# A change to a kernel

A Trainium2 kernel in Tile. Each change is traced through the code before it is run; then its result is given, and at the end why.

## The inputs

From the reference program:

~~~python
D_MODEL = 1024
BATCH = 1
SEQ = 512
DEPTH = 1
HEAD_DIM = 64
DIL_GROUPS = ((128, 1), (512, 4), (2048, 16))
DIL_HEADS = 4
DIL_WIDTH = len(DIL_GROUPS) * DIL_HEADS * HEAD_DIM
DIL_OUT = DIL_HEADS * HEAD_DIM
SWA_Q_HEADS = 16
SWA_KV_HEADS = 2
SWA_REP = SWA_Q_HEADS // SWA_KV_HEADS
SWA_WINDOW = 128
SWA_Q_WIDTH = SWA_Q_HEADS * HEAD_DIM
SWA_KV_WIDTH = SWA_KV_HEADS * HEAD_DIM
N_ALIBI_HEADS = SWA_Q_HEADS + len(DIL_GROUPS) * DIL_HEADS
ATTN_BLOCK = 128
SPLIT_SIZES = (DIL_WIDTH, DIL_WIDTH, DIL_WIDTH, SWA_Q_WIDTH, SWA_KV_WIDTH, SWA_KV_WIDTH, D_MODEL, D_MODEL)
SPLIT_POINTS = tuple(sum(SPLIT_SIZES[:i + 1]) for i in range(len(SPLIT_SIZES) - 1))
IN_COLS = sum(SPLIT_SIZES)
N_EXPERTS = 32
TOP_K = 4
D_FF = 1024
SWIGLU_LIMIT = 7.0
SWIGLU_ALPHA = 1.702
MOE_BLOCK = 128
LN_EPS = 1e-5
DEEPNORM_ALPHA = (2 * DEPTH) ** 0.25
DEEPNORM_BETA = (8 * DEPTH) ** -0.25
NEG_INF = -1e30
kernel_name = "hybrid_dilated_swa_sink_moe_deepnorm"
def setup_inputs(seed: int = 0) -> dict:
    key = jax.random.key(seed)
    ks = jax.random.split(key, 20)
    f32 = jnp.float32
    beta = DEEPNORM_BETA
    col_scale = jnp.concatenate([
        jnp.ones((2 * DIL_WIDTH,), f32), jnp.full((DIL_WIDTH,), beta, f32),
        jnp.ones((SWA_Q_WIDTH + SWA_KV_WIDTH,), f32), jnp.full((SWA_KV_WIDTH,), beta, f32),
        jnp.ones((2 * D_MODEL,), f32)])
    nrm = lambda k, shape: jax.random.normal(k, shape, f32)
    return {
        "x": nrm(ks[0], (BATCH, SEQ, D_MODEL)),
        "w_in": nrm(ks[1], (DEPTH, D_MODEL, IN_COLS)) * (D_MODEL ** -0.5) * col_scale,
        "sinks": 0.5 * nrm(ks[2], (DEPTH, SWA_Q_HEADS)),
        "w_proj_a": nrm(ks[3], (DEPTH, DIL_OUT, D_MODEL)) * (DIL_OUT ** -0.5),
        "w_proj_b": nrm(ks[4], (DEPTH, SWA_Q_WIDTH, D_MODEL)) * (SWA_Q_WIDTH ** -0.5),
        "w_out": nrm(ks[5], (DEPTH, D_MODEL, D_MODEL)) * (D_MODEL ** -0.5) * beta,
        "ln1_g": 1.0 + 0.05 * nrm(ks[6], (DEPTH, D_MODEL)),
        "ln1_b": 0.02 * nrm(ks[7], (DEPTH, D_MODEL)),
        "router_w": nrm(ks[8], (DEPTH, D_MODEL, N_EXPERTS)) * (D_MODEL ** -0.5),
        "router_b": 0.01 * nrm(ks[9], (DEPTH, N_EXPERTS)),
        "w_gate": nrm(ks[10], (DEPTH, N_EXPERTS, D_MODEL, D_FF)) * (D_MODEL ** -0.5),
        "b_gate": 0.02 * nrm(ks[11], (DEPTH, N_EXPERTS, D_FF)),
        "w_up": nrm(ks[12], (DEPTH, N_EXPERTS, D_MODEL, D_FF)) * (D_MODEL ** -0.5),
        "b_up": 0.02 * nrm(ks[13], (DEPTH, N_EXPERTS, D_FF)),
        "w_down": nrm(ks[14], (DEPTH, N_EXPERTS, D_FF, D_MODEL)) * (D_FF ** -0.5) * beta,
        "b_down": 0.02 * nrm(ks[15], (DEPTH, N_EXPERTS, D_MODEL)),
        "ln2_g": 1.0 + 0.05 * nrm(ks[16], (DEPTH, D_MODEL)),
        "ln2_b": 0.02 * nrm(ks[17], (DEPTH, D_MODEL)),
    }
def setup_inputs(seed=0):
    import zlib
    import numpy as np
    out = dict(_drawn_inputs(seed))
    spreads = {}
    factors = {'sinks': 5.587,
     'router_b': 2.882,
     'b_gate': 8.0,
     'b_up': 8.0,
     'b_down': 6.411,
     'ln2_b': 2.881}
    for name, (base, spread) in spreads.items():
        noise = np.random.default_rng([zlib.crc32(name.encode()), seed]).standard_normal(out[name].shape)
        drawn = base * np.exp(spread * noise) if base else spread * noise
        out[name] = __import__('jax').numpy.asarray(drawn.astype(out[name].dtype))
    for name, factor in factors.items():
        out[name] = (out[name] * factor).astype(out[name].dtype)
    return out
~~~

## The kernel

This version passes the check below.

~~~python
import math
import numpy as np
import concourse.bass as bass
import concourse.tile as tile
from concourse import mybir
F32 = mybir.dt.float32
F32R = mybir.dt.float32r
BF16 = mybir.dt.bfloat16
U32 = mybir.dt.uint32
I32 = mybir.dt.int32
AF = mybir.ActivationFunctionType
ALU = mybir.AluOpType
AX = mybir.AxisListType
PSUM = bass.MemoryType.PSUM
DRAM = bass.MemoryType.DRAM
P = 128
S = 512
D = 1024
KT = D // P
NE = 32
R = 96
NT = S // P
NB_MAX = -(-S // R)
ALPHA = 2.0 ** 0.25
EPS = 1e-5
BIG = 1e34
SLOPES = [float(np.exp2(np.float32(-8.0) * np.float32(h) / np.float32(28))) for h in range(1, 29)]
C_ID, C_U, C_IOTA, C_COL = 0, 128, 256, 384
C_W = 400
M_DIL, M_SWA, M_D4, M_D16 = 0, 384, 768, 896
M_W = 1024
def decoder_kernel(tc, d, dbg=None):
    nc = tc.nc
    V, A, G, T = nc.vector, nc.scalar, nc.gpsimd, nc.tensor
    dbg = dbg or {}
    def mm(out, lhsT, rhs, start, stop, pos=None):
        if pos is None:
            T.matmul(out, lhsT, rhs, start=start, stop=stop)
        else:
            T.matmul(out, lhsT, rhs, start=start, stop=stop, tile_position=pos)
    cst = tc.alloc_tile_pool(name="cst", bufs=1, side="left")
    C = cst.tile([P, C_W], F32, name="C")
    nc.scalar.dma_start(C, d["consts"])
    ident = C[:, C_ID:C_ID + P]
    ring_a = tc.alloc_tile_pool(name="ring_a", bufs=3, side="left")
    ring = [ring_a, None]
    spl = tc.alloc_tile_pool(name="spl", bufs=3, side="left")
    n_ring = [0]
    def load_chunk(src, n, name):
        pool = ring[0]
        if ring[1] is not None and n_ring[0] % 12 >= 3:
            pool = ring[1]
        n_ring[0] += 1
        t = pool.tile([P, 2048], F32, name=name, tag="w")
        nc.sync.dma_start(t[:, :n], src)
        return t
    def split(src, n, name):
        wh = spl.tile([P, 1024], F32R, name="wh" + name, tag="wh")
        wl = spl.tile([P, 1024], F32R, name="wl" + name, tag="wl")
        A.copy(wh[:, :n], src)
        V.tensor_tensor(wl[:, :n], src, wh[:, :n], op=ALU.subtract)
        return wh, wl
    psA = tc.alloc_tile_pool(name="psA", bufs=2, space=PSUM)
    psS = tc.alloc_tile_pool(name="psS", bufs=3, space=PSUM)
    psT = tc.alloc_tile_pool(name="psT", bufs=2, space=PSUM)
    psO = tc.alloc_tile_pool(name="psO", bufs=1, space=PSUM)
    p_out = tc.alloc_tile_pool(name="p_out", bufs=1, side="right")
    p_x = tc.alloc_tile_pool(name="p_x", bufs=1, side="right")
    p_att = tc.alloc_tile_pool(name="p_att", bufs=1, side="right")
    oT_h = [p_out.tile([P, S], F32R, name=f"oTh{c}") for c in range(10)]
    oT_l = [p_out.tile([P, S], F32R, name=f"oTl{c}") for c in range(10)]
    xh = [p_x.tile([P, 2, S], F32R, name=f"xh{k}") for k in range(4)]
    xl = [p_x.tile([P, 2, S], F32R, name=f"xl{k}") for k in range(4)]
    for c in range(4):
        xc = load_chunk(d["xT"][c], 1024, f"x{c}")
        x3 = xc[:, :1024].rearrange("p (k s) -> p k s", k=2)
        A.copy(xh[c], x3)
        V.tensor_tensor(xl[c], x3, xh[c], op=ALU.subtract)
    def xs(part, k):
        return (xh if part == 0 else xl)[k // 2][:, k % 2, :]
    masks = p_att.tile([P, M_W], F32, name="masks")
    nc.scalar.dma_start(masks, d["masks"])
    sink_bc = p_att.tile([P, 16], F32, name="sink_bc")
    nc.scalar.dma_start(sink_bc, d["sinks"].partition_broadcast(P))
    nsink = p_att.tile([P, 16], F32, name="nsink")
    V.tensor_scalar(nsink, sink_bc, -1.0, None, op0=ALU.mult)
    COMBOS = ((0, 0), (1, 0), (0, 1))
    def proj_tile(halves, col, ps):
        n = 0
        for hf in range(2):
            for kk in range(4):
                k = hf * 4 + kk
                for xp, wp in COMBOS:
                    w = halves[hf][wp].rearrange("p (k c) -> p k c", k=4)[:, kk, col * P:(col + 1) * P]
                    mm(ps, w, xs(xp, k), n == 0, n == 23)
                    n += 1
    def w_in_chunk(i):
        ch = load_chunk(d["w_in"][i], 2048, f"win{i}")
        return [split(ch[:, hf * 1024:(hf + 1) * 1024], 1024, f"in{i}_{hf}") for hf in range(2)]
    def qk_tile(halves, col, scale, name):
        ps = psA.tile([P, S], F32, name="ps" + name, tag="acc")
        proj_tile(halves, col, ps)
        t = p_att.tile([P, S], F32, name=name, tag="qk", bufs=10)
        A.mul(t, ps, scale)
        return t
    def tok_ap(row, g, j):
        if g == 0:
            return row[:, j * P:(j + 1) * P]
        return row.rearrange("p (i r) -> p r i", r=4)[:, j, :]
    vdil = [p_att.tile([P, NT, 256], F32, name=f"vd{g}") for g in range(3)]
    def dil_values(g):
        halves = w_in_chunk(3 + g)
        for t in range(NT):
            ps = psA.tile([P, S], F32, name=f"psv{g}_{t}", tag="acc")
            n = 0
            for hf in range(2):
                for kk in range(4):
                    for xp, wp in COMBOS:
                        w = halves[hf][wp].rearrange("p (k c) -> p k c", k=4)[:, kk, :]
                        mm(ps[:, :256], tok_ap(xs(xp, hf * 4 + kk), g, t), w, n == 0, n == 23)
                        n += 1
            A.copy(vdil[g][:, t, :], ps[:, :256])
    DBLK = [(0, j, kb) for j in range(NT) for kb in (j - 1, j) if kb >= 0]
    DBLK += [(1, j, j) for j in range(NT)] + [(2, j, j) for j in range(NT)]
    def pcol(g, j, kb):
        if g == 0:
            return j * 256 + (kb - j + 1) * 128
        return 1024 + (g - 1) * 512 + j * 128
    def evac_out(ps, c):
        A.copy(oT_h[c], ps)
        V.tensor_tensor(oT_l[c], ps, oT_h[c], op=ALU.subtract)
    def dil_pair(p, qk):
        st = [p_att.tile([P, NT, 4], F32, name=f"dst{p}{g}", tag=f"dst{g}", bufs=2) for g in range(3)]
        probs = [p_att.tile([P, 2048], F32, name=f"pd{p}_{hh}", tag="probs", bufs=2) for hh in range(2)]
        for hh in range(2):
            h = 2 * p + hh
            hs = slice(64 * hh, 64 * hh + 64)
            pr = probs[hh]
            for g in range(3):
                q, k = qk[g]
                sl = SLOPES[16 + 4 * g + h]
                banks = ((0, 1), (2, 3)) if g == 0 else ((0, 1, 2, 3),)
                for js in banks:
                    ps = psS.tile([P, S], F32, name=f"sd{p}{hh}{g}{js[0]}", tag="s")
                    if g == 0:
                        for n, j in enumerate(js):
                            lo = max(j - 1, 0) * P
                            w = (j + 1) * P - lo
                            c0 = n * 256 + 256 - w
                            mm(ps[:, c0:c0 + w], q[hs, j * P:(j + 1) * P], k[hs, lo:lo + w], True, True,
                               (64 * hh, 0))
                        if js[0] == 0:
                            V.scalar_tensor_tensor(pr[:, 128:512], masks[:, M_DIL:M_DIL + 384], sl,
                                                   ps[:, 128:512], op0=ALU.mult, op1=ALU.add)
                            V.tensor_reduce(st[0][:, 0, hh:hh + 1], pr[:, 128:256], axis=AX.X, op=ALU.max, negate=True)
                            V.tensor_reduce(st[0][:, 1, hh:hh + 1], pr[:, 256:512], axis=AX.X, op=ALU.max, negate=True)
                        else:
                            dst = pr[:, 512:1024].rearrange("p (b k) -> p b k", b=2)
                            V.scalar_tensor_tensor(
                                dst, masks[:, None, M_DIL + 128:M_DIL + 384].broadcast_to([P, 2, 256]), sl,
                                ps.rearrange("p (b k) -> p b k", b=2), op0=ALU.mult, op1=ALU.add)
                            V.tensor_reduce(st[0][:, 2:4, hh], dst, axis=AX.X, op=ALU.max, negate=True)
                    else:
                        for j in js:
                            mm(ps[:, j * P:(j + 1) * P], tok_ap(q[hs, :], g, j), tok_ap(k[hs, :], g, j), True, True,
                               (64 * hh, 0))
                        m0 = M_D4 if g == 1 else M_D16
                        c0 = 1024 + (g - 1) * 512
                        dst = pr[:, c0:c0 + 512].rearrange("p (b k) -> p b k", b=4)
                        V.scalar_tensor_tensor(
                            dst, masks[:, None, m0:m0 + P].broadcast_to([P, 4, P]), sl,
                            ps.rearrange("p (b k) -> p b k", b=4), op0=ALU.mult, op1=ALU.add)
                        V.tensor_reduce(st[g][:, :, hh], dst, axis=AX.X, op=ALU.max, negate=True)
                    for j in js:
                        kb0 = max(j - 1, 0) if g == 0 else j
                        c0, c1 = pcol(g, j, kb0), pcol(g, j, j) + P
                        A.activation(pr[:, c0:c1], pr[:, c0:c1], AF.Exp, bias=st[g][:, j, hh:hh + 1],
                                     accum_out=st[g][:, j, 2 + hh:3 + hh])
        def reordered(src, n, to_dilated, name):
            ps = psO.tile([P, S], F32, name=f"rr{name}{p}", tag="o")
            for j in range(NT):
                T.transpose(tok_ap(ps[:n, :], 0 if to_dilated else 1, j), src[:, j, :], ident)
            row = p_att.tile([4, S], F32, name=f"row{name}{p}", tag="row")
            V.tensor_copy(row[:n], ps[:n, :])
            ps = psO.tile([P, S], F32, name=f"rc{name}{p}", tag="o")
            for j in range(NT):
                T.transpose(ps[:, j * n:(j + 1) * n], tok_ap(row[:n, :], 1 if to_dilated else 0, j), ident[:n, :n])
            return ps
        s0 = reordered(st[0], 4, True, "s")
        st0 = p_att.tile([P, NT, 4], F32, name=f"st0{p}", tag="st0")
        V.tensor_copy(st0, s0[:, :16].rearrange("p (j c) -> p j c", j=NT))
        sts = [st0, st[1], st[2]]
        z = p_att.tile([P, NT, 2], F32, name=f"z{p}", tag="z")
        tmp = p_att.tile([P, NT, 2], F32, name=f"ztmp{p}", tag="ztmp")
        fw = [p_att.tile([P, NT, 2], F32, name=f"fw{p}{g}", tag=f"fw{g}") for g in range(3)]
        V.tensor_tensor(z, sts[0][:, :, 0:2], sts[1][:, :, 0:2], op=ALU.min)
        V.tensor_tensor(z, z, sts[2][:, :, 0:2], op=ALU.min)
        for g in range(3):
            V.tensor_tensor(fw[g], z, sts[g][:, :, 0:2], op=ALU.subtract)
            A.activation(fw[g], fw[g], AF.Exp)
        V.tensor_tensor(z, fw[0], sts[0][:, :, 2:4], op=ALU.mult)
        for g in (1, 2):
            V.tensor_tensor(tmp, fw[g], sts[g][:, :, 2:4], op=ALU.mult)
            V.tensor_tensor(z, z, tmp, op=ALU.add)
        V.reciprocal(z, z)
        for g in range(3):
            V.tensor_tensor(fw[g], fw[g], z, op=ALU.mult)
        f0 = reordered(fw[0], 2, False, "f")
        V.tensor_copy(fw[0], f0[:, :8].rearrange("p (j c) -> p j c", j=NT))
        po = psO.tile([P, S], F32, name=f"po{p}", tag="o")
        for hh in range(2):
            pr = probs[hh]
            for g in range(3):
                for j in range(NT):
                    kb0 = max(j - 1, 0) if g == 0 else j
                    c0, c1 = pcol(g, j, kb0), pcol(g, j, j) + P
                    V.tensor_scalar(pr[:, c0:c1], pr[:, c0:c1], fw[g][:, j, hh:hh + 1], None, op0=ALU.mult)
            for b0 in range(0, 15, 4):
                blks = DBLK[b0:b0 + 4]
                pt = psT.tile([P, S], F32, name=f"ptp{p}{hh}{b0}", tag="t")
                for n, (g, j, kb) in enumerate(blks):
                    c0 = pcol(g, j, kb)
                    T.transpose(pt[:, n * P:(n + 1) * P], pr[:, c0:c0 + P], ident)
                pts = p_att.tile([P, S], F32, name=f"pts{p}{hh}{b0}", tag="pts", bufs=3)
                A.copy(pts[:, :len(blks) * P], pt[:, :len(blks) * P])
                for n, (g, j, kb) in enumerate(blks):
                    mm(tok_ap(po[64 * hh:64 * hh + 64, :], g, j),
                       vdil[g][:, kb, (2 * p + hh) * 64:(2 * p + hh) * 64 + 64],
                       pts[:, n * P:(n + 1) * P], b0 + n == 0, b0 + n == 14, (0, 64 * hh))
        evac_out(po, p)
    def dil_qk(p, base):
        qk = []
        for g in range(3):
            halves = w_in_chunk(base + g)
            qk.append((qk_tile(halves, 0, 0.125, f"q{p}{g}"), qk_tile(halves, 1, 1.0, f"k{p}{g}")))
        return qk
    qk0 = dil_qk(0, 0)
    for g in range(3):
        dil_values(g)
    dil_pair(0, qk0)
    qk1 = dil_qk(1, 6)
    dil_pair(1, qk1)
    halves = w_in_chunk(9)
    kb_t = qk_tile(halves, 0, 1.0, "kswa")
    vT = qk_tile(halves, 1, 1.0, "vTswa")
    vps = psT.tile([P, S], F32, name="vps", tag="t")
    for t in range(NT):
        T.transpose(vps[:, t * P:(t + 1) * P], vT[:, t * P:(t + 1) * P], ident)
    vswa = p_att.tile([P, NT, P], F32, name="vswa")
    A.copy(vswa, vps.rearrange("p (t c) -> p t c", t=NT))
    def swa_pair(i, q):
        nm = p_att.tile([P, 2, NT], F32, name=f"snm{i}", tag="snm", bufs=2)
        den = p_att.tile([P, 2, NT], F32, name=f"sden{i}", tag="sden", bufs=2)
        es = p_att.tile([P, 2, NT], F32, name=f"ses{i}", tag="ses", bufs=2)
        pr = p_att.tile([P, 2048], F32, name=f"pb{i}", tag="probs", bufs=2)
        pr4 = pr.rearrange("p (h j k) -> p h j k", h=2, j=NT)
        for js in ((0, 1), (2, 3)):
            banks = [psS.tile([P, S], F32, name=f"ss{i}{js[0]}{hh}", tag="s") for hh in range(2)]
            for n, j in enumerate(js):
                lo = max(j - 1, 0) * P
                w = (j + 1) * P - lo
                c0 = n * 256 + 256 - w
                for hh in range(2):
                    hs = slice(64 * hh, 64 * hh + 64)
                    mm(banks[hh][:, c0:c0 + w], q[hs, j * P:(j + 1) * P], kb_t[hs, lo:lo + w], True, True,
                       (64 * hh, 0))
            for hh in range(2):
                sl = SLOPES[i + 8 * hh]
                if js[0] == 0:
                    flat = pr[:, hh * 1024 + 128:hh * 1024 + 512]
                    V.scalar_tensor_tensor(flat, masks[:, M_SWA:M_SWA + 384], sl, banks[hh][:, 128:512],
                                           op0=ALU.mult, op1=ALU.add)
                    V.tensor_reduce(nm[:, hh, 0:1], flat[:, 0:128], axis=AX.X, op=ALU.max, negate=True)
                    V.tensor_reduce(nm[:, hh, 1:2], flat[:, 128:384], axis=AX.X, op=ALU.max, negate=True)
                else:
                    V.scalar_tensor_tensor(
                        pr4[:, hh, 2:4, :], masks[:, None, M_SWA + 128:M_SWA + 384].broadcast_to([P, 2, 256]), sl,
                        banks[hh].rearrange("p (b k) -> p b k", b=2), op0=ALU.mult, op1=ALU.add)
                    V.tensor_reduce(nm[:, hh, 2:4], pr4[:, hh, 2:4, :], axis=AX.X, op=ALU.max, negate=True)
                V.tensor_scalar(nm[:, hh, js[0]:js[0] + 2], nm[:, hh, js[0]:js[0] + 2],
                                nsink[:, i + 8 * hh:i + 8 * hh + 1], None, op0=ALU.min)
                for j in js:
                    k0 = 128 if j == 0 else 0
                    A.activation(pr4[:, hh, j, k0:], pr4[:, hh, j, k0:], AF.Exp, bias=nm[:, hh, j:j + 1],
                                 accum_out=den[:, hh, j:j + 1])
        for hh in range(2):
            A.activation(es[:, hh, :], nm[:, hh, :], AF.Exp, bias=sink_bc[:, i + 8 * hh:i + 8 * hh + 1])
        V.tensor_tensor(den, den, es, op=ALU.add)
        V.reciprocal(den, den)
        po = psO.tile([P, S], F32, name=f"pob{i}", tag="o")
        for j in range(NT):
            kbs = [j] if j == 0 else [j - 1, j]
            w = P * len(kbs)
            for hh in range(2):
                V.tensor_scalar(pr4[:, hh, j, 256 - w:], pr4[:, hh, j, 256 - w:], den[:, hh, j:j + 1], None,
                                op0=ALU.mult)
            pt = psT.tile([P, S], F32, name=f"ptb{i}{j}", tag="t")
            n = 0
            for hh in range(2):
                for kb in kbs:
                    c0 = 128 + (kb - j) * 128
                    T.transpose(pt[:, n * P:(n + 1) * P], pr4[:, hh, j, c0:c0 + P], ident)
                    n += 1
            pts = p_att.tile([P, S], F32, name=f"ptsb{i}{j}", tag="pts", bufs=3)
            A.copy(pts[:, :n * P], pt[:, :n * P])
            n = 0
            for hh in range(2):
                for kb in kbs:
                    mm(po[64 * hh:64 * hh + 64, j * P:(j + 1) * P], vswa[:, kb, 64 * hh:64 * hh + 64],
                       pts[:, n * P:(n + 1) * P], kb == kbs[0], kb == j, (0, 64 * hh))
                    n += 1
        evac_out(po, 2 + i)
    for c in range(4):
        halves = w_in_chunk(10 + c)
        qa = qk_tile(halves, 0, 0.125, f"qs{2 * c}")
        qb = qk_tile(halves, 1, 0.125, f"qs{2 * c + 1}")
        swa_pair(2 * c, qa)
        swa_pair(2 * c + 1, qb)
    p_att.release()
    if "oT" in dbg:
        for c in range(10):
            nc.sync.dma_start(dbg["oT"][0, c], oT_h[c].bitcast(F32))
            nc.sync.dma_start(dbg["oT"][1, c], oT_l[c].bitcast(F32))
    rt = tc.alloc_tile_pool(name="rt", bufs=1, side="left")
    mg = tc.alloc_tile_pool(name="mg", bufs=1, side="left")
    mh = [mg.tile([P, S], F32R, name=f"mh{c}") for c in range(KT)]
    ml = [mg.tile([P, S], F32R, name=f"ml{c}") for c in range(KT)]
    p_gate = tc.alloc_tile_pool(name="p_gate", bufs=2, side="right")
    for dt in range(KT):
        halves = w_in_chunk(14 + dt)
        sg = []
        for n in range(2):
            ps = psA.tile([P, S], F32, name=f"psg{dt}{n}", tag="acc")
            proj_tile(halves, n, ps)
            s = p_gate.tile([P, S], F32, name=f"sg{dt}{n}", tag=f"sg{n}")
            A.activation(s, ps, AF.Sigmoid)
            sg.append(s)
        ch = load_chunk(d["w_proj"][dt], 1280, f"wpj{dt}")
        parts = [split(ch[:, hf * 640:(hf + 1) * 640], 640, f"pj{dt}_{hf}") for hf in range(2)]
        for n, cs in enumerate((range(0, 2), range(2, 10))):
            ps = psS.tile([P, S], F32, name=f"psp{dt}{n}", tag="s")
            for c in cs:
                for xp, wp in COMBOS:
                    w = parts[c // 5][wp][:, (c % 5) * P:(c % 5 + 1) * P]
                    mm(ps, w, (oT_h if xp == 0 else oT_l)[c], c == cs[0] and (xp, wp) == (0, 0),
                       c == cs[-1] and (xp, wp) == (0, 1))
            V.tensor_tensor(sg[n], sg[n], ps, op=ALU.mult)
        V.tensor_tensor(sg[0], sg[0], sg[1], op=ALU.add)
        A.copy(mh[dt], sg[0])
        V.tensor_tensor(ml[dt], sg[0], mh[dt], op=ALU.subtract)
    p_gate.release()
    p_x.release()
    p_out.release()
    ring_b = tc.alloc_tile_pool(name="ring_b", bufs=9, side="right")
    ring[1] = ring_b
    n_ring[0] = 0
    dpool = tc.alloc_tile_pool(name="dp", bufs=1, space=DRAM)
    y_dram = dpool.tile([S, D], F32, name="y_dram")
    acc_dram = dpool.tile([S + P, D], F32, name="acc_dram")
    p_ln = tc.alloc_tile_pool(name="p_ln", bufs=1, side="left")
    g1 = p_ln.tile([P, D], F32, name="g1")
    b1 = p_ln.tile([P, D], F32, name="b1")
    nc.scalar.dma_start(g1, d["ln1_g"].partition_broadcast(P))
    nc.scalar.dma_start(b1, d["ln1_b"].partition_broadcast(P))
    rw = p_ln.tile([P, KT, NE], F32, name="rw")
    nc.scalar.dma_start(rw, d["router_w"])
    rb = p_ln.tile([P, NE], F32, name="rb")
    nc.scalar.dma_start(rb, d["router_b"].partition_broadcast(P))
    ubf = p_ln.tile([P, P], BF16, name="ubf")
    V.tensor_copy(ubf, C[:, C_U:C_U + P])
    obf = p_ln.tile([P, P], BF16, name="obf")
    V.memset(obf, 1.0)
    mask = p_ln.tile([P, NT, NE], F32, name="mask")
    maskb = p_ln.tile([P, NT, NE], BF16, name="maskb")
    gat = p_ln.tile([P, NT, NE], F32, name="gat")
    pos1 = rt.tile([P, NT, NE], F32, name="pos1")
    cnt = rt.tile([P, NE], F32, name="cnt")
    meta = rt.tile([P, NT, NE, 6], BF16, name="meta")
    def layer_norm_stats(r, name, pool):
        st = pool.tile([P, 2, 6], F32, name="st" + name, tag="st", bufs=2)
        mv = pool.tile([P, 2], F32, name="mv" + name, tag="mv", bufs=2)
        rs = pool.tile([P, 1], F32, name="rs" + name, tag="rs", bufs=2)
        for n in range(2):
            V.bn_stats(st[:, n, :], r[:, n * 512:(n + 1) * 512])
        V.bn_aggr(mv, st)
        A.activation(rs, mv[:, 1:2], AF.Sqrt, bias=C[:, C_COL + 4:C_COL + 5])
        V.reciprocal(rs, rs)
        return mv, rs
    def mix_pair(tp):
        ps = [[(psA if tt == 0 else psS).tile([P, S], F32, name=f"mx{tp}{tt}{n}", tag="acc" if tt == 0 else "s")
               for n in range(2)] for tt in range(2)]
        for c in range(4):
            ch = load_chunk(d["w_out"][c], 2048, f"wo{tp}{c}")
            for kk in range(2):
                k = 2 * c + kk
                w = split(ch[:, kk * 1024:(kk + 1) * 1024], 1024, f"wo{tp}{c}{kk}")
                for tt in range(2):
                    t = 2 * tp + tt
                    for xp, wp in COMBOS:
                        for n in range(2):
                            mm(ps[tt][n], (mh if xp == 0 else ml)[k][:, t * P:(t + 1) * P],
                               w[wp][:, n * 512:(n + 1) * 512], k == 0 and (xp, wp) == (0, 0),
                               k == KT - 1 and (xp, wp) == (0, 1))
        for tt in range(2):
            token_tile(2 * tp + tt, ps[tt])
    def token_tile(t, ps):
        r = p_ln.tile([P, D], F32, name=f"r{t}", tag="r", bufs=1)
        y = p_ln.tile([P, D], F32, name=f"y{t}", tag="y", bufs=2)
        nc.scalar.dma_start(r, d["x"][t * P:(t + 1) * P, :])
        for n in range(2):
            cs = slice(n * 512, (n + 1) * 512)
            V.scalar_tensor_tensor(r[:, cs], r[:, cs], ALPHA, ps[n], op0=ALU.mult, op1=ALU.add)
        mv, rs = layer_norm_stats(r, f"a{t}", p_ln)
        V.tensor_scalar(y, r, mv[:, 0:1], rs, op0=ALU.subtract, op1=ALU.mult)
        V.tensor_tensor(y, y, g1, op=ALU.mult)
        V.tensor_tensor(y, y, b1, op=ALU.add)
        G.dma_start(y_dram[t * P:(t + 1) * P, :], y)
        ya = p_ln.tile([P, D], F32, name=f"ya{t}", tag="r", bufs=1)
        A.mul(ya, y, ALPHA)
        G.dma_start(acc_dram[t * P:(t + 1) * P, :], ya)
        if "y" in dbg:
            nc.sync.dma_start(dbg["y"][t * P:(t + 1) * P, :], y)
        yT = p_ln.tile([P, KT, P], F32, name=f"yT{t}", tag="yT", bufs=1)
        for n in range(2):
            pt = psT.tile([P, S], F32, name=f"yTp{t}{n}", tag="t")
            for k in range(4):
                T.transpose(pt[:, k * P:(k + 1) * P], y[:, (4 * n + k) * P:(4 * n + k + 1) * P], ident)
            A.copy(yT[:, 4 * n:4 * n + 4, :], pt.rearrange("p (k c) -> p k c", k=4))
        pl = psO.tile([P, S], F32, name=f"pl{t}", tag="o")
        for k in range(KT):
            mm(pl[:, :NE], yT[:, k, :], rw[:, k, :], k == 0, k == KT - 1)
        lg = p_ln.tile([P, NE], F32, name=f"lg{t}", tag="lg", bufs=2)
        V.tensor_tensor(lg, pl[:, :NE], rb, op=ALU.add)
        if "lg" in dbg:
            nc.sync.dma_start(dbg["lg"][t * P:(t + 1) * P, :], lg)
        v8 = p_ln.tile([P, 8], F32, name=f"v8{t}", tag="v8", bufs=2)
        i8 = p_ln.tile([P, 8], U32, name=f"i8{t}", tag="i8", bufs=2)
        if8 = p_ln.tile([P, 8], F32, name=f"if8{t}", tag="if8", bufs=2)
        V.max(v8, lg)
        V.max_index(i8, v8, lg)
        V.tensor_copy(if8, i8)
        nmx = p_ln.tile([P, 1], F32, name=f"nmx{t}", tag="nmx", bufs=2)
        se = p_ln.tile([P, 1], F32, name=f"se{t}", tag="se", bufs=2)
        g4 = p_ln.tile([P, 4], F32, name=f"g4{t}", tag="g4", bufs=2)
        V.tensor_scalar(nmx, v8[:, 0:1], -1.0, None, op0=ALU.mult)
        A.activation(g4, v8[:, 0:4], AF.Exp, bias=nmx, accum_out=se)
        V.reciprocal(se, se)
        V.tensor_scalar(g4, g4, se, None, op0=ALU.mult)
        oh = p_ln.tile([P, 4, NE], F32, name=f"oh{t}", tag="oh", bufs=2)
        ohg = p_ln.tile([P, 4, NE], F32, name=f"ohg{t}", tag="ohg", bufs=2)
        for k in range(4):
            V.tensor_scalar(oh[:, k, :], C[:, C_IOTA:C_IOTA + NE], if8[:, k:k + 1], None, op0=ALU.is_equal)
            V.tensor_scalar(ohg[:, k, :], oh[:, k, :], g4[:, k:k + 1], None, op0=ALU.mult)
        V.tensor_reduce(mask[:, t, :], oh.rearrange("p k e -> p e k"), axis=AX.X, op=ALU.add)
        V.tensor_reduce(gat[:, t, :], ohg.rearrange("p k e -> p e k"), axis=AX.X, op=ALU.add)
        V.tensor_copy(maskb[:, t, :], mask[:, t, :])
        pp = psO.tile([P, S], F32, name=f"pp{t}", tag="o")
        for tt in range(t + 1):
            mm(pp[:, :NE], ubf if tt == t else obf, maskb[:, tt, :], tt == 0, tt == t)
        V.scalar_tensor_tensor(pos1[:, t, :], pp[:, :NE], 1.0, mask[:, t, :], op0=ALU.add, op1=ALU.mult)
        gr = p_ln.tile([P, NE], F32, name=f"gr{t}", tag="gr", bufs=2)
        V.tensor_copy(meta[:, t, :, 3], gat[:, t, :])
        V.tensor_tensor(gr, gat[:, t, :], meta[:, t, :, 3], op=ALU.subtract)
        V.tensor_copy(meta[:, t, :, 4], gr)
        V.tensor_tensor(gr, gr, meta[:, t, :, 4], op=ALU.subtract)
        V.tensor_copy(meta[:, t, :, 5], gr)
        V.memset(meta[:, t, :, 0], float(t * P))
        V.tensor_copy(meta[:, t, :, 1], C[:, C_COL:C_COL + 1].to_broadcast([P, NE]))
        V.memset(meta[:, t, :, 2], 1.0)
    for tp in range(2):
        mix_pair(tp)
    pc = psO.tile([P, S], F32, name="pc", tag="o")
    for t in range(NT):
        mm(pc[:, :NE], obf, maskb[:, t, :], t == 0, t == NT - 1)
    V.tensor_copy(cnt, pc[:, :NE])
    p_ln.release()
    mg.release()
    for pool in (psO, psT, psS, psA):
        pool.release()
    psG = tc.alloc_tile_pool(name="psG", bufs=4, space=PSUM)
    psD = tc.alloc_tile_pool(name="psD", bufs=2, space=PSUM)
    psX = tc.alloc_tile_pool(name="psX", bufs=2, space=PSUM)
    mo = tc.alloc_tile_pool(name="mo", bufs=1, side="left")
    bh = mo.tile([64, 3072], F32R, name="bh")
    for c in range(3):
        bt = mo.tile([64, 1024], F32, name=f"bt{c}", tag="bt")
        nc.scalar.dma_start(bt[0:32], d["bias"][:, c * 1024:(c + 1) * 1024])
        nc.scalar.dma_start(bt[32:64], d["bias"][:, c * 1024:(c + 1) * 1024])
        cs = slice(c * 1024, (c + 1) * 1024)
        A.copy(bh[:, cs], bt)
        V.tensor_tensor(bh[32:64, cs], bt[32:64], bh[32:64, cs], op=ALU.subtract)
    iota1 = C[:, C_IOTA + 1:C_IOTA + 1 + R]
    def slots(name, place, info, which):
        oh = mo.tile([P, NT, R], BF16, name=f"oh{name}", tag="oh", bufs=2)
        V.tensor_tensor(oh, iota1[:, None, :].broadcast_to([P, NT, R]), place.broadcast_to([P, NT, R]),
                        op=ALU.is_equal)
        pm = psX.tile([P, S], F32, name=f"pm{name}", tag="t")
        for t in range(NT):
            mm(pm[:R, :6], oh[:, t, :], info(t), t == 0, t == NT - 1)
        sm = mo.tile([P, 8], F32, name=f"sm{name}", tag="sm", bufs=3)
        ix = mo.tile([P, 2], U32, name=f"ix{name}", tag="ix", bufs=3)
        V.tensor_copy(sm[:R, :6], pm[:R, :6])
        V.tensor_tensor(sm[:R, 0:1], sm[:R, 0:1], sm[:R, 1:2], op=ALU.add)
        V.tensor_scalar(sm[:R, 2:3], sm[:R, 2:3], C[:R, C_COL + 2:C_COL + 3], C[:R, C_COL + 1:C_COL + 2],
                        op0=ALU.mult, op1=ALU.add)
        V.tensor_tensor(sm[:R, 1:2], sm[:R, 0:1], sm[:R, 2:3], op=ALU.add)
        V.tensor_copy(ix[:R], sm[:R, 0:2])
        V.tensor_tensor(sm[:R, 3:4], sm[:R, 3:4], sm[:R, 4:5], op=ALU.add)
        V.tensor_tensor(sm[:R, 3:4], sm[:R, 3:4], sm[:R, 5:6], op=ALU.add)
        x = mo.tile([P, D], F32, name=f"xg{name}", tag="xg", bufs=2)
        G.indirect_dma_start(out=x[:R], out_offset=None, in_=y_dram[:, :],
                             in_offset=bass.IndirectOffsetOnAxis(ap=ix[:R, 0:1], axis=0))
        sel = mo.tile([64, R], F32R, name=f"sel{name}", tag="sel", bufs=2)
        V.tensor_scalar(sel, C[:64, C_COL + 3:C_COL + 4].to_broadcast([64, R]), which, None, op0=ALU.is_equal)
        return x, sm, ix, sel
    def transposed(src, n, name, bufs=2):
        th = mo.tile([P, n, R], F32R, name="th" + name, tag=f"th{n}", bufs=bufs)
        tl = mo.tile([P, n, R], F32R, name="tl" + name, tag=f"tl{n}", bufs=bufs)
        for b in range(0, n, 4):
            pt = psX.tile([P, S], F32, name=f"pt{name}{b}", tag="t")
            p3 = pt[:, :4 * R].rearrange("p (k r) -> p k r", k=4)
            for k in range(4):
                T.transpose(p3[:, k, :], src[:R, (b + k) * P:(b + k + 1) * P], ident[:R, :R])
            A.copy(th[:, b:b + 4, :], p3)
            V.tensor_tensor(tl[:, b:b + 4, :], p3, th[:, b:b + 4, :], op=ALU.subtract)
        return th, tl
    def ffn(e, chunk, state):
        x, sm, ix, sel = state
        xt = transposed(x, KT, f"x{e}")
        pd = [psD.tile([P, S], F32, name=f"pd{e}{n}", tag="d") for n in range(2)]
        hts = []
        for half in range(2):
            pg = [psG.tile([P, S], F32, name=f"pg{e}{half}{n}", tag="g") for n in range(2)]
            for n in range(2):
                c0 = half * 1024 + n * 512
                mm(pg[n][:R, :], sel, bh[:, c0:c0 + 512], True, False)
            for c in range(4):
                ch = chunk(half * 4 + c)
                for kk in range(2):
                    k = 2 * c + kk
                    w = split(ch[:, kk * 1024:(kk + 1) * 1024], 1024, f"g{e}{half}{k}")
                    for xp, wp in COMBOS:
                        for n in range(2):
                            mm(pg[n][:R, :], xt[xp][:, k, :], w[wp][:, n * 512:(n + 1) * 512], False,
                               k == KT - 1 and (xp, wp) == (0, 1))
            gt = mo.tile([P, 512], F32, name=f"gt{e}{half}", tag="gt", bufs=2)
            sg = mo.tile([P, 512], F32, name=f"sg{e}{half}", tag="sg", bufs=2)
            up = mo.tile([P, 512], F32, name=f"up{e}{half}", tag="up", bufs=2)
            V.tensor_scalar(gt[:R], pg[0][:R], 7.0, None, op0=ALU.min)
            A.activation(sg[:R], gt[:R], AF.Sigmoid, scale=1.702)
            V.tensor_scalar(up[:R], pg[1][:R], 7.0, -7.0, op0=ALU.min, op1=ALU.max)
            V.scalar_tensor_tensor(up[:R], up[:R], 1.0, gt[:R], op0=ALU.add, op1=ALU.mult)
            V.tensor_tensor(up[:R], up[:R], sg[:R], op=ALU.mult)
            hts.append(transposed(up, 4, f"h{e}{half}"))
        for n in range(2):
            mm(pd[n][:R, :], sel, bh[:, 2048 + n * 512:2560 + n * 512], True, False)
        for c in range(4):
            ch = chunk(8 + c)
            for kk in range(2):
                k = 2 * c + kk
                w = split(ch[:, kk * 1024:(kk + 1) * 1024], 1024, f"d{e}{k}")
                for xp, wp in COMBOS:
                    for n in range(2):
                        mm(pd[n][:R, :], hts[k // 4][xp][:, k % 4, :], w[wp][:, n * 512:(n + 1) * 512], False,
                           k == KT - 1 and (xp, wp) == (0, 1))
        ys = mo.tile([P, D], F32, name=f"ys{e}", tag="ys", bufs=2)
        for n in range(2):
            A.mul(ys[:R, n * 512:(n + 1) * 512], pd[n][:R, :], sm[:R, 3:4])
        G.indirect_dma_start(out=acc_dram[:, :], out_offset=bass.IndirectOffsetOnAxis(ap=ix[:R, 1:2], axis=0),
                             in_=ys[:R], in_offset=None, compute_op=ALU.add)
    def own_slots(e):
        return slots(e, pos1[:, :, e:e + 1], lambda t: meta[:, t, e, :], float(e))
    n_exp = dbg.get("experts", NE)
    states = {0: own_slots(0)}
    for e in range(n_exp):
        if e + 1 < n_exp:
            states[e + 1] = own_slots(e + 1)
        ffn(e, lambda c, e=e: load_chunk(d["w_exp"][e, c], 2048, f"we{e}_{c}"), states.pop(e))
    cum = [mo.tile([P, NE], F32, name=f"cum{n}") for n in range(2)]
    V.tensor_scalar(cum[0], cnt, float(R), None, op0=ALU.is_gt)
    for j in range(2, NB_MAX):
        V.scalar_tensor_tensor(cum[0], cnt, float(j * R), cum[0], op0=ALU.is_gt, op1=ALU.add)
    for n, step in enumerate((1, 2, 4, 8, 16)):
        a, b = cum[n % 2], cum[1 - n % 2]
        V.tensor_copy(b[:, :step], a[:, :step])
        V.tensor_tensor(b[:, step:], a[:, step:], a[:, :NE - step], op=ALU.add)
    cum = cum[1]
    total = mo.tile([1, 1], I32, name="total")
    V.tensor_copy(total, cum[0:1, NE - 1:NE])
    blk = mo.tile([P, 1], F32, name="blk")
    V.memset(blk, 0.0)
    n_more = nc.values_load(total, min_val=0, max_val=NT * 4 * P // R)
    with tc.If(n_more > 0):
        with tc.For_i(0, n_more, 1):
            done = mo.tile([P, NE], F32, name="done")
            eb = mo.tile([P, 1], F32, name="eb")
            base = mo.tile([P, 1], F32, name="base")
            ei = mo.tile([1, 1], I32, name="ei")
            V.tensor_scalar(done, cum, blk, None, op0=ALU.is_le)
            V.tensor_reduce(eb, done, axis=AX.X, op=ALU.add)
            V.tensor_copy(ei, eb[0:1])
            V.tensor_tensor(done, done, cum, op=ALU.mult)
            V.tensor_reduce(base, done, axis=AX.X, op=ALU.max)
            V.tensor_tensor(base, blk, base, op=ALU.subtract)
            V.tensor_scalar(base, base, 1.0, float(R), op0=ALU.add, op1=ALU.mult)
            V.tensor_scalar(blk, blk, 1.0, None, op0=ALU.add)
            one = mo.tile([P, NE], F32, name="one")
            V.tensor_scalar(one, C[:, C_IOTA:C_IOTA + NE], eb, None, op0=ALU.is_equal)
            picked = mo.tile([P, NT, NE], F32, name="picked")
            place = mo.tile([P, NT], F32, name="place")
            info = mo.tile([P, NT, 6], BF16, name="info")
            one_t = one[:, None, :].broadcast_to([P, NT, NE])
            V.tensor_tensor(picked, pos1, one_t, op=ALU.mult)
            V.tensor_reduce(place, picked, axis=AX.X, op=ALU.add)
            V.tensor_scalar(place, place, base, None, op0=ALU.subtract)
            V.tensor_copy(info[:, :, 0:3], meta[:, :, 0, 0:3])
            for c in range(3, 6):
                V.tensor_tensor(picked, meta[:, :, :, c], one_t, op=ALU.mult)
                V.tensor_reduce(info[:, :, c], picked, axis=AX.X, op=ALU.max)
            er = nc.values_load(ei, engines=[mybir.EngineType.SP], min_val=0, max_val=NE - 1)
            state = slots("o", place[:, :, None], lambda t: info[:, t, :], eb[:64])
            ffn("o", lambda c: load_chunk(d["w_exp"][bass.ds(er, 1), c][0], 2048, f"weo_{c}"), state)
    ring_b.release()
    p_f = tc.alloc_tile_pool(name="p_f", bufs=1, side="right")
    g2 = p_f.tile([P, D], F32, name="g2")
    b2 = p_f.tile([P, D], F32, name="b2")
    nc.scalar.dma_start(g2, d["ln2_g"].partition_broadcast(P))
    nc.scalar.dma_start(b2, d["ln2_b"].partition_broadcast(P))
    for t in range(NT):
        r = p_f.tile([P, D], F32, name=f"fr{t}", tag="fr", bufs=2)
        nc.sync.dma_start(r, acc_dram[t * P:(t + 1) * P, :])
        mv, rs = layer_norm_stats(r, f"f{t}", p_f)
        V.tensor_scalar(r, r, mv[:, 0:1], rs, op0=ALU.subtract, op1=ALU.mult)
        V.tensor_tensor(r, r, g2, op=ALU.mult)
        V.tensor_tensor(r, r, b2, op=ALU.add)
        nc.sync.dma_start(d["out"][t * P:(t + 1) * P, :], r)
    for pool in (p_f, mo, psX, psD, psG, dpool, rt, spl, ring_a, cst):
        pool.release()
def _consts():
    i = np.arange(P)
    c = np.zeros((P, C_W), np.float32)
    c[:, C_ID:C_ID + P] = np.eye(P)
    c[:, C_U:C_U + P] = i[:, None] < i[None, :]
    c[:, C_IOTA:C_IOTA + P] = i[None, :]
    c[:, C_COL] = i
    c[:, C_COL + 1] = S + i
    c[:, C_COL + 2] = -(S + i)
    c[:, C_COL + 3] = i % 32
    c[:, C_COL + 4] = EPS
    m = np.zeros((P, M_W), np.float32)
    far = lambda dist, ok: np.where(ok, -dist, -BIG)
    q, k = i[:, None], i[None, :]
    w = q - np.arange(256)[None, :] + P
    for c0, most in ((M_DIL, 128), (M_SWA, 127)):
        m[:, c0:c0 + P] = far(q - k, q >= k)
        m[:, c0 + P:c0 + 384] = far(w, (w >= 0) & (w <= most))
    m[:, M_D4:M_D4 + P] = far(4 * (q - k), q >= k)
    m[:, M_D16:M_D16 + P] = far(4 * (q - k), (q >= k) & ((q - k) % 4 == 0))
    return c, m
def _layout(x, w_in, sinks, w_proj_a, w_proj_b, w_out, ln1_g, ln1_b, router_w, router_b,
            w_gate, b_gate, w_up, b_up, w_down, b_down, ln2_g, ln2_b):
    f = lambda a: np.ascontiguousarray(np.asarray(a))
    x, w_in = np.asarray(x)[0], np.asarray(w_in)[0]
    aq, ak, av, bq, bk, bv, ga, gb = np.split(w_in, np.cumsum([768, 768, 768, 1024, 128, 128, 1024])[:7], axis=1)
    chunks = []
    def add(*cols):
        w = np.concatenate(cols, axis=1)
        chunks.append(w.reshape(2, 4, P, 256).transpose(2, 0, 1, 3).reshape(P, 2048))
    tile_of = lambda a, i: a[:, i * P:(i + 1) * P]
    for g in range(3):
        add(tile_of(aq, 2 * g), tile_of(ak, 2 * g))
    for g in range(3):
        add(av[:, g * 256:(g + 1) * 256])
    for g in range(3):
        add(tile_of(aq, 2 * g + 1), tile_of(ak, 2 * g + 1))
    add(bk, bv)
    pair = lambda i: np.concatenate([bq[:, i * 64:(i + 1) * 64], bq[:, (8 + i) * 64:(9 + i) * 64]], axis=1)
    for c in range(4):
        add(pair(2 * c), pair(2 * c + 1))
    for t in range(KT):
        add(tile_of(ga, t), tile_of(gb, t))
    wa = np.asarray(w_proj_a)[0]
    wb = np.asarray(w_proj_b)[0].reshape(2, 8, 64, D).transpose(1, 0, 2, 3).reshape(D, D)
    wp = np.concatenate([wa, wb], axis=0).reshape(10, P, KT, P).transpose(2, 1, 0, 3).reshape(KT, P, 1280)
    kx = lambda w: w.reshape(4, 2, P, -1).transpose(0, 2, 1, 3).reshape(4, P, -1)
    wg, wu, wd = (np.asarray(a)[0] for a in (w_gate, w_up, w_down))
    gu = np.stack([wg.reshape(NE, 4, 2, P, 2, 512), wu.reshape(NE, 4, 2, P, 2, 512)], axis=5)
    gu = gu.transpose(0, 4, 1, 3, 2, 5, 6).reshape(NE, 8, P, 2048)
    dn = wd.reshape(NE, 4, 2, P, D).transpose(0, 1, 3, 2, 4).reshape(NE, 4, P, 2048)
    bg, bu, bd = (np.asarray(a)[0] for a in (b_gate, b_up, b_down))
    bias = np.concatenate([bg[:, :512], bu[:, :512], bg[:, 512:], bu[:, 512:], bd], axis=1)
    consts, masks = _consts()
    return {
        "x": f(x), "xT": f(kx(f(x.T))), "w_in": f(np.stack(chunks)), "w_proj": f(wp),
        "w_out": f(kx(np.asarray(w_out)[0])), "sinks": f(np.asarray(sinks)[0]),
        "ln1_g": f(np.asarray(ln1_g)[0]), "ln1_b": f(np.asarray(ln1_b)[0]),
        "router_w": f(np.asarray(router_w)[0].reshape(KT, P, NE).transpose(1, 0, 2)),
        "router_b": f(np.asarray(router_b)[0]),
        "w_exp": f(np.concatenate([gu, dn], axis=1)), "bias": f(bias),
        "ln2_g": f(np.asarray(ln2_g)[0]), "ln2_b": f(np.asarray(ln2_b)[0]),
        "consts": consts, "masks": masks,
    }
def kernel(**inputs):
    import concourse.bacc as _bacc
    from concourse.bass_utils import run_bass_kernel_spmd as _run
    nc = _bacc.Bacc("TRN2", target_bir_lowering=False, num_devices=1)
    arrays = {f"in_{k}_dram": v for k, v in _layout(**inputs).items()}
    d = {k[3:-5]: nc.dram_tensor(k, v.shape, mybir.dt.from_np(v.dtype), kind="ExternalInput").ap()
         for k, v in arrays.items()}
    d["out"] = nc.dram_tensor("out_0_dram", (S, D), F32, kind="ExternalOutput").ap()
    with tile.TileContext(nc) as tc:
        decoder_kernel(tc, d)
    r = _run(nc, [arrays], core_ids=[0])
    return r.results[0]["out_0_dram"].reshape(1, S, D)
~~~

## The check

Each version is built for the chip and then run in the instruction-level simulator with its race detector on. The run must end, and the outputs must be finite and agree with the reference within bounds. A version can fail by a data race, a semaphore race, a deadlock, NaN or inf, wrong values, a read of memory that it has not written, or a refusal by the build. The simulator fills memory that was never written with NaN and refuses most reads of bytes that still belong to an earlier tile. Tile gives a tile its slot at its first write; tiles of one tag take their slots in the order in which the code first writes them, while other ready work may be reordered; a deadlock over slots is found when the kernel is built. The race detector takes semaphore waits and drains, with what follows from them, as order. Queue order serves between TensorE's matmuls and transposes, except in the row-tile case below; on another engine it does not order a compute instruction's write after an earlier compute instruction's read, whatever the distance. It also counts as data races, when nothing orders them, two engines on one PSUM bank and 32-partition quadrant, reads included; two matmuls from different row tiles of one tiling mode into one bank and quadrant; and two Pool instructions in which different Q7 cores both read or both write the same 16 partitions, the cores being counted from each operand's start partition. A wait on an engine's compute instruction covers its earlier compute instructions. Most reads of SBUF or PSUM bytes last written under another tensor's name are refused, padding included.

## Change 1, to the kernel above

~~~diff
--- before.py
+++ after.py
@@ -613,10 +613,12 @@
             V.tensor_tensor(picked, pos1, one_t, op=ALU.mult)
             V.tensor_reduce(place, picked, axis=AX.X, op=ALU.add)
             V.tensor_scalar(place, place, base, None, op0=ALU.subtract)
+            weight = mo.tile([P, NT, 3], F32, name="weight")
+            for c in range(3):
+                V.tensor_tensor(picked, meta[:, :, :, 3 + c], one_t, op=ALU.mult)
+                V.tensor_reduce(weight[:, :, c], picked, axis=AX.X, op=ALU.add)
             V.tensor_copy(info[:, :, 0:3], meta[:, :, 0, 0:3])
-            for c in range(3, 6):
-                V.tensor_tensor(picked, meta[:, :, :, c], one_t, op=ALU.mult)
-                V.tensor_reduce(info[:, :, c], picked, axis=AX.X, op=ALU.max)
+            V.tensor_copy(info[:, :, 3:6], weight)
             er = nc.values_load(ei, engines=[mybir.EngineType.SP], min_val=0, max_val=NE - 1)
             state = slots("o", place[:, :, None], lambda t: info[:, t, :], eb[:64])
             ffn("o", lambda c: load_chunk(d["w_exp"][bass.ds(er, 1), c][0], 2048, f"weo_{c}"), state)
~~~

### Trace

1. The diff, in order.
   - New tile `weight = mo.tile([P, NT, 3], F32, name="weight")`: pool `mo`, left side, own tag, one buffer, created in the dynamic loop body.
   - New loop for c = 0, 1, 2: multiplies `meta[:, :, :, 3 + c]` by `one_t` into `picked`, then reduces with add into `weight[:, :, c]`.
   - The `info[:, :, 0:3]` copy is unchanged but now comes after that loop.
   - The old loop with `op=ALU.max` into bf16 `info[:, :, c]` is gone. `V.tensor_copy(info[:, :, 3:6], weight)` replaces it. No PSUM bank or explicit semaphore is touched.

2. Indices. c = 0 reads meta column 3, c = 1 column 4, c = 2 column 5, of a last dim of size 6. The old range(3, 6) read the same columns. Columns 0, 1 and 2 of `weight` are all written, each [128, 4] with element step 3. The copy reads [128, 4, 3] and writes [128, 4, 3] at step 6 in `info`. Shapes agree and all 12 elements per partition have a writer.

3. Is `meta` fully written under its own name? `token_tile` writes `meta[:, t, :, 3]`, `[..., 4]` and `[..., 5]` over all 32 experts for t = 0..3. `meta` lives in `rt`, which is released only at the end, so `mg.release()` and `p_ln.release()` leave it alone. Those bytes are live.

4. Does replacing max by add change the number? `one` comes from `is_equal` of the iota with `eb`. Since `eb` counts the experts with cum <= blk, it is an integer from 0 to 31 while blk < total, so exactly one of 32 entries is 1. For t = 1 and eb = 5, say, the sum is meta[p,1,5,c] plus 31 signed zeros, which is exact in fp32. Piece 3 is the rounded gate and is non-negative. Pieces 4 and 5 are residuals, from `V.tensor_tensor(gr, gat[:, t, :], meta[:, t, :, 3], op=ALU.subtract)`, and can be negative. Under max a negative residual met the zeros and became 0; under add it survives. The new result therefore matches what `own_slots` feeds directly, and moves toward the reference.

5. Does rounding creep in at the final copy? Each fp32 sum equals a value already stored as bf16, so the cast into `info` is exact. `slots` then matmuls `oh` with `info(t)` and adds columns 3, 4 and 5 in fp32, rebuilding the gate.

6. Could the builder's low-precision accumulation check object? The add reduction now ends in `weight`, which is F32; the bf16 output comes from a plain `tensor_copy`. The multiply takes one bf16 and one fp32 SBUF input and writes fp32, the same operand forms as the removed multiply. VectorE converts inputs to fp32 internally, and all operands start at partition 0, so the Trainium skill's different-quadrant hazard does not arise. Element alignment holds: `info` column 3 starts 6 bytes in, legal for bf16, and `weight` is fp32 at multiples of 4.

7. Ordering on `picked`, one buffer. Trip 0 of c: multiply writes it, reduce reads it. Trip 1 multiplies over it, a write after a read on VectorE. Trip 2 repeats this, and before them `place` has read it. Does queue order alone have to carry this? No: these are tracked tile accesses outside any critical section, so the needed waits are generated from the RAW, WAR and WAW relations. The copy of `weight` likewise waits for the three reduces. `info` has two writers on disjoint columns, both on VectorE, before the TensorE reads in `slots`.

8. Dynamic loop: is `weight` left held across trips? Its last reader is the copy to `info`, in the same body, and nothing later names it. On the next trip all its columns are rewritten before the copy, and the default back edge is a full barrier. Its tag has a single allocation in the body, so no second tile waits for the slot, and no cycle forms.

9. Space. `weight` adds 48 bytes per partition, 64 padded. Approximate phase total: `cst` 1.6 KB, `ring_a` 24.6, `spl` 24.6, `rt` 2.2, `mo` 67.3, `ring_b` 73.7, about 194 KB against 213 KB usable. Some 19 KB remain.

10. Weighing. The riskiest new access is the read of all of `weight` by the copy; it is closed by `V.tensor_reduce(weight[:, :, c], ...)` running for c = 0, 1 and 2. The arithmetic is exact and preserves negative residuals, the accumulator is fp32, and the reuse of `picked` is tracked. The forecast is that this version meets the check.

Verdict before the run: it passes the check (chance of passing: 96 in 100).

### Result

The version passed the check.

## Why change 1 passed

A near version was refused by the build:

~~~text
ValueError: Not accumulating in float32! This might be a precision bug. Fix or silence `with nc.allow_low_precision(reason=...):`
  line 712, in kernel: decoder_kernel(tc, d)
  line 619, in decoder_kernel: V.tensor_reduce(info[:, :, c], picked, axis=AX.X, op=ALU.add)
~~~

From that version to this one:

~~~diff
--- before.py
+++ after.py
@@ -614,8 +614,10 @@
             V.tensor_reduce(place, picked, axis=AX.X, op=ALU.add)
             V.tensor_scalar(place, place, base, None, op0=ALU.subtract)
+            weight = mo.tile([P, NT, 3], F32, name="weight")
+            for c in range(3):
+                V.tensor_tensor(picked, meta[:, :, :, 3 + c], one_t, op=ALU.mult)
+                V.tensor_reduce(weight[:, :, c], picked, axis=AX.X, op=ALU.add)
             V.tensor_copy(info[:, :, 0:3], meta[:, :, 0, 0:3])
-            for c in range(3, 6):
-                V.tensor_tensor(picked, meta[:, :, :, c], one_t, op=ALU.mult)
-                V.tensor_reduce(info[:, :, c], picked, axis=AX.X, op=ALU.add)
+            V.tensor_copy(info[:, :, 3:6], weight)
             er = nc.values_load(ei, engines=[mybir.EngineType.SP], min_val=0, max_val=NE - 1)
             state = slots("o", place[:, :, None], lambda t: info[:, t, :], eb[:64])
~~~

The easiest place to break was the accumulation dtype. The near version reduced with `op=ALU.add` straight into `info[:, :, c]`. Since `info` is BF16, the build refused with "Not accumulating in float32!", naming that line. This version reduces with add into `weight = mo.tile([P, NT, 3], F32, name="weight")` and narrows afterwards with `V.tensor_copy(info[:, :, 3:6], weight)`, which accumulates nothing. The rule comes from the message. The older `op=ALU.max` into the same BF16 columns built in the starting kernel.

The values hold by the code. `one` has a single 1 among 32 experts, so each sum is one stored BF16 piece plus zeros, and the copy back to BF16 is exact. The add keeps negative residuals in columns 4 and 5, where max against zeros gave 0. The loop over c = 0, 1, 2 writes all three columns of `weight` before the copy reads them. `picked` is rewritten each trip, but these are tracked tile accesses, so Tile generates the waits.

On a chip. No chip run of this version is shown, and a pass in the simulator leaves that open.

The trace in hindsight. Step 6 decided it: the add reduction "now ends in `weight`, which is F32", and the BF16 output comes from a plain copy. The near version's message confirms that the builder makes this check. Step 4's exactness and step 5's narrowing follow from the code. The space sum of step 9 recounts to 193,984 bytes per partition against about 212,800, about 19 KB free. The pass settles the doubt about a slot cycle in step 8, for the build only; the reuse of `picked` in step 7 it settles for the simulator only if the loop ran on these inputs, and nothing shown says that it did.

To carry over. When a max reduction becomes an add reduction, check the dtype of its output tile: without `nc.allow_low_precision(reason=...)` this builder refuses an add reduction into BF16, while an add reduction into F32 followed by a `tensor_copy` to BF16 builds.
